# A change to a kernel

A Trainium2 kernel in raw Bass. Each change is traced through the code before it is run; then its result is given, and at the end why.

## The inputs

From the reference program:

~~~python
D_MODEL = 1024
BATCH = 1
SEQ = 256
DEPTH = 1
MEM_LEN = 256
HEAD_DIM = 64
N_HEADS = D_MODEL // HEAD_DIM
N_KV_GROUPS = 4
HEADS_PER_GROUP = N_HEADS // N_KV_GROUPS
CMP_BLOCK = 32
CMP_STRIDE = 16
SEL_BLOCK = 64
SEL_TOP_N = 16
WINDOW = 512
Q_BLOCK = 128
SEL_Q_CHUNK = 16
CONV_CH = D_MODEL
CONV_WIDTH = 31
X_HEADS = 4
X_HEAD_DIM = D_MODEL // X_HEADS
D_FF = int(math.ceil(8 * D_MODEL / 3 / 256)) * 256
REL_BUCKETS = 32
REL_MAX_DIST = 128
EPS = 1e-6
SPLIT_SIZES = (
    2 * CONV_CH,
    N_HEADS * HEAD_DIM,
    N_KV_GROUPS * HEAD_DIM,
    N_KV_GROUPS * HEAD_DIM,
    N_KV_GROUPS * HEAD_DIM,
    N_KV_GROUPS * HEAD_DIM,
    N_KV_GROUPS * HEAD_DIM,
    N_KV_GROUPS * HEAD_DIM,
    3 * N_HEADS,
    D_MODEL,
    D_MODEL,
)
N_IN = sum(SPLIT_SIZES)
SPLIT_POINTS = tuple(int(v) for v in np.cumsum(SPLIT_SIZES)[:-1])
D_MIX = D_MODEL
D_A = D_MIX // 2
D_B = D_MIX - D_A
A_GROUPS = 8
A_GROUP_DIM = D_A // A_GROUPS
CHUNK = 128
B_HEADS = 8
N_KEYS = 128
def setup_inputs(seed=0):
    out = dict(first_inputs(seed))
    for name, value in second_inputs(seed + 1).items():
        if name != "x":
            out[name + "_2"] = value
    return out
def setup_inputs(seed=0):
    import zlib
    import numpy as np
    out = dict(_drawn_inputs(seed))
    spreads = {}
    factors = {'norm_mix_g': 3.104,
     'conv_ln_g': 2.726,
     'norm_x_g': 6.649,
     'ln_v_g_2': 10.55,
     'ln_v_b_2': 9.861,
     'b_spatial_2': 10.412,
     'out_norm_a_g_2': 10.774,
     'out_norm_b_g_2': 10.305,
     'norm2_g_2': 9.936,
     'final_norm_g_2': 8.178,
     'conv_dw_b': 3.234,
     'conv_ln_b': 4.726,
     'norm_ffn_g': 4.305}
    for name, (base, spread) in spreads.items():
        noise = np.random.default_rng([zlib.crc32(name.encode()), seed]).standard_normal(out[name].shape)
        drawn = base * np.exp(spread * noise) if base else spread * noise
        out[name] = __import__('jax').numpy.asarray(drawn.astype(out[name].dtype))
    for name, factor in factors.items():
        out[name] = (out[name] * factor).astype(out[name].dtype)
    return out
~~~

## The kernel

This version passes the check below. Parts that the changes do not touch are left out, as marked.

~~~python
from contextlib import ExitStack
import math
import numpy as np
import concourse.bass as bass
from concourse import mybir
F32 = mybir.dt.float32
F32R = mybir.dt.float32r
U32 = mybir.dt.uint32
ALU = mybir.AluOpType
ACT = mybir.ActivationFunctionType
AX = mybir.AxisListType.X
P = 128
S = 256
TT = S // P
SHIFTS = 16
D = 1024
KC = D // P
RING = 4
EPS = 1e-6
NEG = -1e30
MAX_FLOOR = -1e29
G, R, HD = 4, 4, 64
NH = G * R
CONV_W = 31
CMP_BLOCK, CMP_STRIDE = 32, 16
NCMP = (S - CMP_BLOCK) // CMP_STRIDE + 1
XH, XHD = 4, 256
FC = 22
H2, HD2 = 8, 64
PH, TOPK, NK = 8, 16, 128
NEXP = 128
EARLY = NEXP // 2
TB = 4
# ... lines 34 to 40 stand in the diff
    FIRST[_name] = UNITS
    UNITS += _n
(G_MIX, G_X, G_FFN, G_FINAL, G_NORM1, G_NORM2, CONV_B, CONV_LNG, CONV_LNB, G_OUT2, G_BOTH) = range(11)
def build(nc, stream, xT_d, memT_d, cols_d, dw_d, onehot_d, relb_d, pos_d, w1_d, w2_d, ident_d, iota_d,
          lnv_d, rope_d, wsT_d, bs_d, lc_d, skT_d, fg_d, out_d):
    ctx = ExitStack()
    with ctx:
# ... lines 48 to 52 left out
        w_hi = sb("ring_hi", [P, RING, D], F32R)
        w_lo = sb("ring_lo", [P, RING, D], F32R)
        a_hi = sb("operand_hi", [P, KC, S], F32R)
        a_lo = sb("operand_lo", [P, KC, S], F32R)
# ... lines 57 to 61 left out
        cols = sb("gain_columns", [P, 11, KC])
        std = sb("std", [P, S])
# ... lines 64 to 67 left out
        mx = sb("row_max", [P, 2, 6])
        sums = sb("row_sum", [P, 2, 6])
        rinv = sb("row_scale", [P, 2, 6])
# ... lines 71 to 80 left out
        xT = at(0, KC, S)
# ... lines 82 to 112 left out
        ua, va = at(6144, TT, 512), at(7168, TT, 512)
        q2, k2, v2 = (at(8192 + 1024 * n, TT, 512) for n in range(3))
        wsT = at(11264, 8, P)
        lnv = at(12288, 2, 512)
        rope = at(13312, TT, 2, 32)
        bs = at(13440, 8)
        stat = at(13448, 32)
        qk2T = at(13824, 2, 4, S)
        lc = at(15872, TT, S)
        mix = at(16384, 2, TT, 512)
        tmpA = at(18432, TT, 512)
        tmpB = at(19456, TT, 512)
        prob2 = at(20480, 2, 512)
        pT2 = at(21504, 2, 512)
# ... lines 127 to 149 left out
        bank = [ctx.enter_context(nc.psum_tensor(f"bank{b}", [P, 512], F32)) for b in range(8)]
        bias_d = nc.dram_tensor("bias_rows", [NH, SHIFTS, 512], F32, kind="Internal")
# ... lines 152 to 154 left out
        unit_done = sem("unit_done")
        bank_free = [sem(f"bank_free{b}") for b in range(8)]
        act_seq, dve_seq, pool_seq = sem("act_seq"), sem("dve_seq"), sem("pool_seq")
        consts_in, const2_in, lnv_in = sem("consts_in"), sem("const2_in"), sem("lnv_in")
# ... lines 159 to 170 left out
        opnd_ready = sem("opnd_ready")
# ... lines 172 to 203 left out
        ln2 = sem("ln2")
        mixed = sem("mixed")
        roped = sem("roped")
        qk_t = sem("qk_t")
        s2 = sem("s2")
        s2_biased = sem("s2_biased")
        s2_exp = sem("s2_exp")
        p2t = sem("p2t")
        o2 = sem("o2")
# ... lines 213 to 222 left out
        ehid_hi = sem("ehid_hi")
        ehid_ready = sem("ehid_ready")
        fin_copy = sem("fin_copy")
        fin_out = sem("fin_out")
        fg_in = sem("fg_in")
# ... lines 228 to 234 stand in the diff
        SQUARED = [1 + KC * (k - 1) for k in range(6)]
        uses, filled, base = [0] * 8, {}, {}
        def emptied(eng, name):
            b, n = filled[name]
            eng.wait_ge(bank_free[b], n)
# ... lines 240 to 260 left out
        def _(pe):
            def take(b, name=None):
                if uses[b]:
                    pe.wait_ge(bank_free[b], uses[b])
                uses[b] += 1
                if name is not None:
                    filled[name] = (b, uses[b])
            def drained(*banks):
                for b in banks:
                    pe.wait_ge(bank_free[b], uses[b])
            def unit(u):
                pe.wait_ge(lo_ready, u + 1)
# ... lines 273 to 276 left out
            def chunk_ready(k, c):
                pe.wait_ge(opnd_ready, READY[k] - KC + c + 1)
            def project_cols(u, b, name=None, first=None):
# ... lines 280 to 282 left out
                for c in range(KC):
                    c0 = slice(c * P, (c + 1) * P)
                    if first is not None:
                        chunk_ready(first, c)
                    m = three(bank[b][:, 0:S], w_hi[:, s, c0], w_lo[:, s, c0], a_hi[:, c, :], a_lo[:, c, :],
                              c == 0, c == KC - 1)
                m.then_inc(unit_done, 1)
            def project_rows(u0, b, name, first=None):
# ... lines 291 to 310 stand in the diff
                else:
                    pe.wait_ge(opnd_ready, READY[k])
            def norm(k, b=3):
                take(b, ("norm", k))
                for c in range(KC):
                    pe.wait_ge(norm_sq, SQUARED[k] + c + 1 if k else 1)
                    m = pe.matmul(bank[b][:, 0:S], ones[:], sq[:, c, :], start=c == 0, stop=c == KC - 1)
                m.then_inc(norm_sum, 1)
# ... lines 319 to 350 left out
            drained(0)
            take(2, "kcmp")
            pe.matmul(bank[2][:, 0:G * NCMP], w2[0:HD, 0, :], cmid[0:HD, 0, :], start=True, stop=True).then_inc(cmp_o, 1)
            drained(1)
# ... lines 355 to 359 left out
            drained(*range(8))
# ... lines 361 to 402 left out
            for t in range(TT):
                t0 = slice(t * P, (t + 1) * P)
                take(4 + t, ("gates", t))
                for c in range(KC):
                    n0 = slice(c * P, c * P + 3 * NH)
# ... lines 408 to 411 left out
            m.then_inc(unit_done, 1)
# ... lines 413 to 415 left out
            drained(4, 5)
# ... lines 417 to 449 left out
            drained(4, 5, 6, 7)
            x_scores(0)
            for h in range(XH):
# ... lines 453 to 462 left out
                drained(2 + s)
# ... lines 464 to 477 left out
            def ffn_up(u, slot, b, free, first=None):
# ... lines 479 to 487 left out
                m.then_inc(unit_done, 1)
            def ffn_down(u, slot, f, par, first=False, last=False):
# ... lines 490 to 495 left out
                m.then_inc(unit_done, 1)
# ... lines 497 to 512 left out
            f = FC - 1
            u = u0 + 2 + 3 * (f - 1)
            for n in range(2):
                ffn_up(u + n, (u + n) % RING, 6 + n, uses[6 + n] + f // 2)
            for b in (4, 5, 6, 7):
                uses[b] += FC // 2
# ... lines 519 to 537 stand in the diff
                    for j in range(2):
                        c = 2 * half + j
                        for t in range(TT):
# ... lines 541 to 546 stand in the diff
                take(b, ("s2", h))
                for t in range(TT):
# ... lines 549 to 559 stand in the diff
                    for t in range(TT):
# ... lines 561 to 573 stand in the diff
                cj += 1
                take(b, ("mixT", c))
                for t in range(TT):
                    m = pe.transpose(bank[b][:, t * P:(t + 1) * P], mix[:, c // 4, t, (c % 4) * P:(c % 4 + 1) * P], ident[:])
                m.then_inc(mix_t, 1)
            operand(O_MIX2)
            for n in range(8):
                project_cols(U["wout2"] + n, 4 + cj % 4, ("wout2", n))
# ... lines 582 to 606 left out
            def expert_up(u, slot, b, free, first=None):
# ... lines 608 to 615 left out
                m.then_inc(unit_done, 1)
# ... lines 617 to 649 left out
            def expert_down(u, slot, n, par, last=False):
                pe.wait_ge(lo_ready, u + 1)
                pe.wait_ge(ehid_ready, n + 1)
                for t in range(TT):
                    t0 = slice(t * P, (t + 1) * P)
                    for half in range(2):
                        n0 = slice(half * 512, (half + 1) * 512)
# ... lines 657 to 660 left out
                m.then_inc(unit_done, 1)
# ... lines 662 to 675 left out
        def _(pool):
            pool.dma_start(hf, memT_d).then_inc(mem_in, 16)
            pool.dma_start(xT, xT_d).then_inc(x_in, 16)
            pool.dma_start(onehot[0:32], onehot_d).then_inc(onehot_in, 16)
            pool.dma_start(relb[0:32], relb_d).then_inc(onehot_in, 16)
            pool.dma_start(cols[:, 0:10, :], cols_d).then_inc(consts_in, 16)
# ... lines 682 to 690 left out
            pool.dma_start(bias_d.ap(), brow[0:NH].unsqueeze(1).to_broadcast([NH, SHIFTS, 512])).then_inc(brow_out, 16)
# ... lines 692 to 707 left out
            for p0 in range(0, P, SHIFTS):
                pool.wait_ge(unit_done, U["uconv"] + 4 + 2 * (p0 // SHIFTS))
                rows = bass.AP(bias_d, P - 1 - p0, [[511, SHIFTS], [SHIFTS * 512, NH], [1, 384]])
                pool.dma_start(bias[p0:p0 + SHIFTS, :, :], rows).then_inc(bias_in, 16)
            for hh in range(NH):
# ... lines 713 to 715 left out
                for b in range(3):
                    for t in range(TT):
                        n0, n1 = [(0, P), (P, 384)][t] if b < 2 else (t * NCMP, (t + 1) * NCMP)
                        v = prob[:, s, 384 * b + n0:384 * b + n1]
                        ins = pool.tensor_scalar(v, v, rinv[:, s, 2 * b + t:2 * b + t + 1], 1.0, ALU.mult, ALU.mult)
                ins.then_inc(scaled, 1)
            for h in range(XH):
                pool.wait_ge(xs_rinv, h + 1)
                emptied(pool, ("xs", h))
                for t in range(TT):
                    v = xprob[:, h % 2, t * S:(t + 1) * S]
                    ins = pool.tensor_scalar(v, v, rinv[:, h % 2, t:t + 1], 1.0, ALU.mult, ALU.mult)
# ... lines 728 to 747 left out
        def _(act):
# ... lines 749 to 754 left out
            def hi_to(n):
                for u in range(rounded[0], min(n, UNITS)):
                    hi(u, u % RING)
                rounded[0] = max(rounded[0], n)
            def after(ins):
                ins.then_inc(act_seq, 1)
                seq[0] += 1
                act.wait_ge(act_seq, seq[0])
# ... lines 763 to 774 left out
            def norm(k, b=3):
                act.wait_ge(norm_sum, k + 1)
                act.activation(std[:], bank[b][:, 0:S], ACT.Sqrt, bias=eps[:, 0:1]).then_inc(bank_free[b], 1)
# ... lines 778 to 795 left out
            def row_std(v, n):
                act.wait_ge(stat_ready, n)
                act.activation(v, v, ACT.Sqrt, bias=eps[:, 0:1]).then_inc(stat_std, 1)
# ... lines 799 to 831 left out
            for odd in range(2):
                r = slice(odd * HD, (odd + 1) * HD)
                k4 = bank[2][r, 0:G * NCMP].rearrange("p (a o n) -> p a o n", a=2, o=2)[:, :, odd, :]
                ins = act.activation(kcmp[r, :].rearrange("p (a n) -> p a n", a=2), k4, ACT.Copy)
            ins.then_inc(bank_free[2], 1)
# ... lines 837 to 839 left out
            def nsa_exp(hh):
                s = hh % 2
                act.wait_ge(biased, hh + 1)
                for b in range(3):
                    for t in range(TT):
                        n0, n1 = [(0, P), (P, 384)][t] if b < 2 else (t * NCMP, (t + 1) * NCMP)
                        v = prob[:, s, 384 * b + n0:384 * b + n1]
                        k = 2 * b + t
                        ins = act.activation(v, v, ACT.Exp, bias=mx[:, s, k:k + 1], accum_out=sums[:, s, k:k + 1])
                ins.then_inc(exped, 1)
# ... lines 850 to 858 left out
            def gate_copy(n):
                act.wait_ge(unit_done, U["gattn"] + n + 1)
                dst = gatt[:, n, :] if n < KC else gcon[:, n - KC, :]
                act.activation(dst, bank[5][:, 0:S], ACT.Copy).then_inc(bank_free[5], 1)
# ... lines 863 to 880 left out
            act.activation(std[:], bank[1][:, 0:S], ACT.Sqrt, bias=eps[:, 0:1]).then_inc(bank_free[1], 1)
            for c in range(KC):
                act.wait_ge(conv_ln, c + 1)
                act.activation(sq[:, c, :], hf[:, c, :], ACT.Silu, bias=cols[:, CONV_LNB, c:c + 1]).then_inc(conv_act, 1)
# ... lines 885 to 890 left out
            def x_exp(h):
# ... lines 892 to 895 left out
                for t in range(TT):
                    ins = act.activation(xprob[:, s, t * S:(t + 1) * S], bank[s][:, t * S:(t + 1) * S], ACT.Exp,
                                         bias=mx[:, s, t:t + 1], accum_out=sums[:, s, t:t + 1])
                ins.then_inc(bank_free[s], 1)
            hi_to(U["xo"] + RING - 1)
            x_exp(0)
            for h in range(XH):
# ... lines 903 to 909 left out
                for k in range(2):
# ... lines 911 to 913 left out
                    act.activation(a_hi[:, c, :], bank[b][:, 0:S], ACT.Copy).then_inc(opnd_hi, 1)
# ... lines 915 to 925 left out
            n0 = base["ffn"]
# ... lines 927 to 930 left out
            with act.Fori(0, 5) as i:
                for k in range(4):
                    u, par = u0 + 2 + 3 * k, (k + 1) % 2
                    hi(i * 12 + (u + 3), (u + 3) % RING)
                    ffn_silu(par, i * 2 + (n0[2 * par] + 1 + (k + 1) // 2))
                    hi(i * 12 + (u + 4), (u + 4) % RING)
                    ffn_hi(par, i * 4 + (k + 1))
                    hi(i * 12 + (u + 5), (u + 5) % RING)
            f = FC - 1
            u = u0 + 2 + 3 * (f - 1)
            rounded[0] = u + 3
            hi_to(u + RING)
# ... lines 943 to 949 stand in the diff
                    squares(c)
            scaled_operand(O_2, G_BOTH)
            pcol, pcolq = stat[:, 24:26], stat[:, 26:28]
# ... lines 953 to 977 stand in the diff
                for t in range(TT):
                    v = prob2[:, s, t * S:(t + 1) * S]
                    ins = act.activation(v, v, ACT.Exp, bias=mx[:, s, t:t + 1], accum_out=sums[:, s, t:t + 1])
                ins.then_inc(s2_exp, 1)
            exp2(0)
            for h in range(H2):
                s = h % 2
                if h + 1 < H2:
                    exp2(h + 1)
                act.wait_ge(p2t, h + 1)
# ... lines 988 to 993 stand in the diff
                b, _ = filled[("mixT", c)]
                act.activation(a_hi[:, c, :], bank[b][:, 0:S], ACT.Copy, scale=cols[:, G_OUT2, c:c + 1]).then_inc(opnd_hi, 1)
            residual_squares("wout2")
            scaled_operand(O_PEER, G_NORM2)
            rcol = sums[:, 1, 0:TT]
# ... lines 999 to 1013 left out
            def early_gelu(i, k):
                u = u0 + k
                hi(i * RING + (u + 3), (u + 3) % RING)
                act.wait_ge(unit_done, i * RING + (u + 1))
                tile = wall[:, bass.ds(i * RING + k, 1), :].rearrange("p a t -> p (a t)")
                act.activation(tile, bank[4 + k % 2][:, 0:S], ACT.Gelu_apprx_tanh).then_inc(bank_free[4 + k % 2], 1)
# ... lines 1020 to 1034 left out
            def late_gelu(i, k):
                u = u0 + k
                hi(i * RING + (u + 3), (u + 3) % RING)
                act.wait_ge(unit_done, i * RING + (u + 1))
                tile = wall[:, bass.ds(i * RING + (EARLY + k), 1), :].rearrange("p a t -> p (a t)")
                act.activation(tile, bank[4 + k % 2][:, 0:S], ACT.Gelu_apprx_tanh).then_inc(bank_free[4 + k % 2], 1)
# ... lines 1041 to 1052 left out
            def down(i, k):
                n = i * RING + k
                act.wait_ge(unit_done, n + u0)
# ... lines 1056 to 1068 left out
            for n in range(NEXP - RING, NEXP - 1):
                act.wait_ge(unit_done, u0 + n)
# ... lines 1071 to 1076 left out
        def _(dve):
            split_done, seq = [0], [0]
# ... lines 1079 to 1082 left out
            def lo_to(n):
                for u in range(split_done[0], min(n, UNITS)):
                    lo(u, u % RING)
                split_done[0] = max(split_done[0], n)
            def after(ins):
                ins.then_inc(dve_seq, 1)
                seq[0] += 1
                dve.wait_ge(dve_seq, seq[0])
            def from_unit(u):
                lo_to(u + RING)
                dve.wait_ge(unit_done, u + 1)
            def rstd(b_name):
                emptied(dve, b_name)
                after(dve.reciprocal(std[:], std[:]))
# ... lines 1097 to 1101 left out
            def scaled_rest(k, gain):
                lo_to(FIRST_USE[k] + RING - 1)
                for c in range(KC):
                    dve.wait_ge(opnd_hi, KC * k + c + 1)
                    dve.scalar_tensor_tensor(a_lo[:, c, :], xT[:, c, :], cols[:, gain, c:c + 1], a_hi[:, c, :].bitcast(F32),
                                             ALU.mult, ALU.subtract).then_inc(opnd_ready, 1)
            def operand_rest(k, source):
                lo_to(FIRST_USE[k] + RING - 1)
                h0 = KC * k
                for c in range(KC):
                    dve.wait_ge(opnd_hi, h0 + c + 1)
                    dve.tensor_tensor(a_lo[:, c, :], source(c), a_hi[:, c, :].bitcast(F32), ALU.subtract)\
                       .then_inc(opnd_ready, 1)
# ... lines 1115 to 1140 left out
            def tap(n):
# ... lines 1142 to 1144 left out
                if k == 0:
                    ins = dve.tensor_scalar(cacc[:, c, :], v, w, cols[:, CONV_B, c:c + 1], ALU.mult, ALU.add)
                else:
                    dve.wait_ge(taps, n - 1)
                    ins = dve.scalar_tensor_tensor(cacc[:, c, :], v, w, cacc[:, c, :], ALU.mult, ALU.add)
# ... lines 1150 to 1162 left out
            def nsa_bias(hh):
# ... lines 1164 to 1167 left out
                for b in range(2):
                    for t in range(TT):
                        n0, n1 = ((0, P), (P, 384))[t]
                        ins = dve.tensor_tensor_reduce(prob[:, s, 384 * b + n0:384 * b + n1], bank[b][:, n0:n1],
# ... lines 1172 to 1174 left out
                for t in range(TT):
                    j0 = CMP_BLOCK - 1 + P * (1 - t)
                    ins = dve.tensor_tensor_reduce(prob[:, s, 768 + t * NCMP:768 + (t + 1) * NCMP],
# ... lines 1178 to 1228 left out
            dve.tensor_tensor(hf, cacc, cacc, ALU.mult).then_inc(conv_cent, 1)
# ... lines 1230 to 1237 left out
            for j in range(KC):
                from_unit(U["pw"] + j) if j < KC - 1 else (lo_to(U["wout"] + RING - 1), dve.wait_ge(unit_done, U["wout"]))
                b, _ = filled[("pw", j)]
                dve.tensor_tensor(cacc[:, j, :], bank[b][:, 0:S], gcon[:, j, :], ALU.mult).then_inc(bank_free[b], 1)
# ... lines 1242 to 1244 left out
                dve.tensor_tensor(hf[:, j, :], cacc[:, j, :], qT[:, j, :], ALU.add).then_inc(y_ready, 1)
# ... lines 1246 to 1254 left out
            def x_max(h):
# ... lines 1256 to 1258 left out
                dve.tensor_scalar(mx[:, s, 0:TT], mx[:, s, 0:TT], -1.0, None, ALU.mult).then_inc(xs_max, 1)
            lo_to(U["xo"] + RING - 1)
            x_max(0)
            for h in range(XH):
# ... lines 1263 to 1268 left out
                dve.reciprocal(rinv[:, s, 0:TT], sums[:, s, 0:TT]).then_inc(xs_rinv, 1)
# ... lines 1270 to 1278 left out
            u0, n0 = U["ffn"], base["ffn"]
            def ffn_pre(u, par):
                dve.wait_ge(unit_done, u + 1)
                dve.tensor_tensor(act2[:, par, :], bank[4 + 2 * par][:, 0:S], std[:], ALU.mult)\
                   .then_inc(bank_free[4 + 2 * par], 1)
            def ffn_gate(u, par, f, n):
                dve.wait_ge(unit_done, u + 2)
# ... lines 1286 to 1289 left out
                dve.tensor_tensor(act2[:, par, :], gate[:, par, :], act2[:, par, :], ALU.mult).then_inc(ffn_prod, 1)
# ... lines 1291 to 1308 left out
            f = FC - 1
            u = u0 + 2 + 3 * (f - 1)
            split_done[0] = u + 3
            lo_to(u + RING)
            ffn_pre(u, 1)
# ... lines 1314 to 1321 stand in the diff
            for b in range(4):
                emptied(dve, ("ffn", b))
            scaled_rest(O_2, G_BOTH)
            pcol, pcolq = stat[:, 24:26], stat[:, 26:28]
            dve.wait_ge(col_sum, 1)
            after(dve.tensor_scalar(pcol, bank[6][:, 0:2 * TT:2], EPS, EPS * EPS, ALU.mult, ALU.add))
            b, _ = filled[("cols", N_2)]
            dve.tensor_tensor(pcol, bank[6][:, 1:2 * TT:2], pcol, ALU.add).then_inc(bank_free[b], 1)
            emptied(dve, ("cols", N_2))
            dve.tensor_copy(stat[:, 28:30], pcol).then_inc(col_std, 1)
            dve.wait_ge(col_std, 2)
# ... lines 1333 to 1353 stand in the diff
            for t in range(TT):
                after(dve.tensor_scalar(va[:, t, :], va[:, t, :], stat[:, 2 * t:2 * t + 1], stat[:, 2 * t + 1:2 * t + 2],
# ... lines 1356 to 1418 stand in the diff
                                                   ALU.add, stat[:, 4 + 2 * k + t:5 + 2 * k + t]))
            dve.tensor_copy(stat[:, 20:21], stat[:, 7:8]).then_inc(stat_ready, 1)
            dve.wait_ge(stat_std, 2)
            after(dve.reciprocal(stat[:, 4:8], stat[:, 4:8]))
            for k in range(2):
                for t in range(TT):
                    dve.tensor_scalar(mix[:, k, t, :], mix[:, k, t, :], stat[:, 4 + 2 * k + t:5 + 2 * k + t], None, ALU.mult)\
                       .then_inc(mix_ready, 1)
            for c in range(KC):
                dve.wait_ge(opnd_hi, KC * O_MIX2 + c + 1)
                b, _ = filled[("mixT", c)]
                dve.scalar_tensor_tensor(a_lo[:, c, :], bank[b][:, 0:S], cols[:, G_OUT2, c:c + 1], a_hi[:, c, :].bitcast(F32),
                                         ALU.mult, ALU.subtract).then_inc(bank_free[b], 1)
# ... lines 1432 to 1436 left out
            dve.reciprocal(rcol, rcol).then_inc(col_std, 1)
# ... lines 1438 to 1443 left out
            for n in range(2 * PH * TT):
                hp, t = n // TT, n % TT
                if n == 4:
                    normed(N_PEER, G_NORM2, hf)
                if n == 2 * PH:
                    operand_rest(O_EXP, lambda c: hf[:, c, :])
                lo_to(U["wq2"] + n + RING - 1)
# ... lines 1451 to 1458 stand in the diff
                after(dve.tensor_tensor(cand[:, t * PH:(t + 1) * PH, :, :], val[:, t, :, 0, :].unsqueeze(3).to_broadcast([P, PH, TOPK, TOPK]),
                                        val[:, t, :, 1, :].unsqueeze(2).to_broadcast([P, PH, TOPK, TOPK]), ALU.add))
            for n in range(TT * PH):
                early_lo(2)
                top16(cand[:, n, :, :].rearrange("p a b -> p (a b)"), cval[:, n, :], cidx[:, n, :], rest)
            dve.tensor_tensor(pick[:, 2, :, :].rearrange("p t (h k) -> p (t h) k", k=TOPK), cval,
                              cval[:, :, 0:1].to_broadcast([P, TT * PH, TOPK]), ALU.subtract).then_inc(c_sub, 1)
# ... lines 1466 to 1490 left out
            def build_hots(n, token, half, q):
# ... lines 1492 to 1496 left out
                dve.tensor_tensor(hot[:, q, :, :], routeT[:, 1, tokens].unsqueeze(2).to_broadcast([P, TB, P]),
                                  iota_k[:].unsqueeze(1).to_broadcast([P, TB, P]), ALU.is_equal).then_inc(hot_built, 1)
            def weighted(n, token, half, q):
# ... lines 1500 to 1502 left out
                dve.tensor_tensor(v, w, v, ALU.mult).then_inc(bank_free[6 + q], 1)
# ... lines 1504 to 1521 left out
            def hidden_lo(n, par):
                dve.wait_ge(ehid_hi, n + 1)
                dve.tensor_tensor(h_lo[:, par, :], wall[:, bass.ds(n, 1), :].rearrange("p a t -> p (a t)"),
                                  h_hi[:, par, :].bitcast(F32), ALU.subtract).then_inc(ehid_ready, 1)
# ... lines 1526 to 1551 left out
            dve.wait_ge(unit_done, UNITS)
# ... lines 1553 to 1562 left out
            for t in range(TT):
                dve.scalar_tensor_tensor(fin[:, t, :], fin[:, t, :], sums[:, 0, t:t + 1], fg, ALU.mult, ALU.mult).then_inc(fin_out, 1)
# ... lines 1565 to 1567 left out
def r_units(w):
    return w.reshape(4, 2, P, 512).transpose(0, 2, 1, 3).reshape(4, P, D)
# ... lines 1570 to 1576 left out
def kernel(**inputs):
# ... lines 1578 to 1591 left out
    ffn = [fa[0], fb[0]]
    for f in range(1, FC):
        ffn += [fa[f], fb[f], fd[f - 1]]
    ffn.append(fd[FC - 1])
    w2i = a["w_in_2"][0]
    eu = a["expert_u_2"][0].reshape(NEXP, P, KC, P).transpose(0, 3, 2, 1).reshape(NEXP, P, D)
    ev = a["expert_v_2"][0].reshape(NEXP, P, D)
    stream = np.concatenate([
        c_units(xkv[:, :D]), r_units(xkv[:, D:D + 512]), r_units(xkv[:, D + 512:]), c_units(wkc), c_units(wvc),
# ... lines 1601 to 1607 stand in the diff
        a["conv_dw_b"][0], a["conv_ln_g"][0], a["conv_ln_b"][0],
        np.concatenate([a["out_norm_a_g_2"][0], a["out_norm_b_g_2"][0]]))], axis=1)
    onehot = np.zeros((32, 512), np.float32)
    m = np.arange(S)
    onehot[distance_buckets()[S - 1 - m], m] = 1.0
    q, k = np.arange(S)[:, None], np.arange(S)[None, :]
    seen = (np.abs(q - k) <= 64).astype(int) + ((q - k) % 4 == 0) + ((q - k) % 16 == 0)
    lc = np.where(seen > 0, np.log(np.maximum(seen, 1)), NEG).astype(np.float32).reshape(TT, P, S).transpose(1, 0, 2)
    inv = (1.0 / (np.float32(10000.0) ** (np.arange(0, HD2, 2, dtype=np.float32) / np.float32(HD2)))).astype(np.float32)
    ang = np.arange(S, dtype=np.float32)[:, None] * inv[None, :]
    rope = np.stack([np.cos(ang), np.sin(ang)], axis=1).astype(np.float32).reshape(TT, P, 2, 32).transpose(1, 0, 2, 3)
    host = {
# ... lines 1620 to 1622 left out
        "ident": np.eye(P, dtype=np.float32), "iota": np.tile(np.arange(P, dtype=np.float32), (P, 1)),
# ... lines 1624 to 1636 left out
~~~

## The check

Each version is built for the chip and then run in the instruction-level simulator with its race detector on. The run must end, and the outputs must be finite and agree with the reference within bounds. A version can fail by a data race, a semaphore race, a deadlock, NaN or inf, wrong values, a read of memory that it has not written, or a refusal by the build. The simulator fills memory that was never written with NaN and refuses most reads of bytes that still belong to an earlier tile.

## Change 1, to the kernel above

~~~diff
--- before.py
+++ after.py
@@ -34,7 +34,7 @@
 BLOCKS = S // TB
 STAGES = [("xk", 8), ("xv", 8), ("kc", 2), ("vc", 2), ("uconv", 16), ("q", 8), ("ks", 2), ("kw", 2), ("gates", 1), ("v", 4),
           ("gattn", 8), ("gconv", 8), ("pw", 8), ("wout", 8), ("xq", 8), ("xo", 8),
-          ("ffn", 3 * FC), ("ua", 4), ("va", 4), ("q2", 4), ("k2", 4), ("v2", 4), ("wout2", 8),
+          ("ffn", 3 * FC), ("va", 4), ("q2", 4), ("k2", 4), ("v2", 4), ("ua", 4), ("wout2", 8),
           ("wq2", 2 * PH), ("expert_u", NEXP), ("expert_v", NEXP)]
 FIRST, UNITS = {}, 0
 for _name, _n in STAGES:
@@ -228,7 +228,7 @@
         stored = sem("stored")
         U = FIRST
         (O_MEM, O_MIX, O_CONV, O_Y, O_X, O_XO, O_FFN, O_2, O_MIX2, O_PEER, O_EXP) = range(11)
-        FIRST_USE = [U[n] for n in ("xk", "kc", "pw", "wout", "xq", "xo", "ffn", "ua", "wout2", "wq2", "expert_u")]
+        FIRST_USE = [U[n] for n in ("xk", "kc", "pw", "wout", "xq", "xo", "ffn", "va", "wout2", "wq2", "expert_u")]
         FROM_PSUM = (O_XO, O_MIX2)
         READY = [KC * (k + 1 - sum(f < k for f in FROM_PSUM)) for k in range(11)]
         (N_MIX, N_X, N_FFN, N_2, N_PEER) = range(5)
@@ -291,20 +291,22 @@
                 for t in range(TT):
                     take(b + t, (name, t))
                 for j in range(4):
-                    s = (u0 + j) % RING
-                    unit(u0 + j)
-                    for k in range(2):
-                        c = 2 * j + k
-                        if first is not None:
-                            chunk_ready(first, c)
-                        n0 = slice(k * 512, (k + 1) * 512)
-                        for t in range(TT):
-                            t0 = slice(t * P, (t + 1) * P)
-                            o = bank[b + t][:, :]
-                            pe.matmul(o, a_hi[:, c, t0], w_hi[:, s, n0], start=c == 0, stop=False)
-                            pe.matmul(o, a_hi[:, c, t0], w_lo[:, s, n0], start=False, stop=False)
-                            m = pe.matmul(o, a_lo[:, c, t0], w_hi[:, s, n0], start=False, stop=c == KC - 1)
-                    m.then_inc(unit_done, 1)
+                    row_unit(u0, j, b, first)
+            def row_unit(u0, j, b, first=None):
+                s = (u0 + j) % RING
+                unit(u0 + j)
+                for k in range(2):
+                    c = 2 * j + k
+                    if first is not None:
+                        chunk_ready(first, c)
+                    n0 = slice(k * 512, (k + 1) * 512)
+                    for t in range(TT):
+                        t0 = slice(t * P, (t + 1) * P)
+                        o = bank[b + t][:, :]
+                        pe.matmul(o, a_hi[:, c, t0], w_hi[:, s, n0], start=c == 0, stop=False)
+                        pe.matmul(o, a_hi[:, c, t0], w_lo[:, s, n0], start=False, stop=False)
+                        m = pe.matmul(o, a_lo[:, c, t0], w_hi[:, s, n0], start=False, stop=c == KC - 1)
+                m.then_inc(unit_done, 1)
             def operand(k):
                 if k in FROM_PSUM:
                     drained(4, 5, 6, 7)
@@ -519,19 +521,11 @@
             ffn_down(u + 2, (u + 2) % RING, f - 1, (f - 1) % 2)
             ffn_down(u + 3, (u + 3) % RING, f, f % 2, last=True)
             norm_cols(N_2, 6)
-            for n, name in enumerate(("ua", "va", "q2", "k2", "v2")):
-                project_rows(U[name], 2 * (n % 2), name, O_2 if n == 0 else None)
-                if n == 0:
-                    norm(N_2, 7)
-            pe.wait_ge(ln2, TT)
-            pe.wait_ge(const2_in, 96)
-            for t in range(TT):
-                take(4 + t, ("mixed", t))
-                for g in range(8):
-                    m = pe.matmul(bank[4 + t][:, g * 64:(g + 1) * 64], wsT[:, g, :], va[:, t, g * 64:(g + 1) * 64],
-                                  start=True, stop=True)
-                m.then_inc(mixed, 1)
-            for n in range(2):
+            project_rows(U["va"], 0, "va", O_2)
+            norm(N_2, 7)
+            project_rows(U["q2"], 2, "q2")
+            project_rows(U["k2"], 0, "k2")
+            def rotated_transposes(n):
                 pe.wait_ge(roped, n + 1)
                 for half in range(2):
                     take(6 + half, ("qk", n, half))
@@ -541,6 +535,9 @@
                             src = (q2, k2)[n][:, t, c * P:(c + 1) * P]
                             m = pe.transpose(bank[6 + half][:, j * S + t * P:j * S + (t + 1) * P], src, ident[:])
                     m.then_inc(qk_t, 1)
+            rotated_transposes(0)
+            project_rows(U["v2"], 4, "v2")
+            rotated_transposes(1)
             drained(0, 1, 6, 7)
             def scores2(h):
                 r, c, b = slice((h % 2) * HD2, (h % 2 + 1) * HD2), h // 2, h % 2
@@ -549,11 +546,34 @@
                     m = pe.matmul(bank[b][:, t * S:(t + 1) * S], qk2T[r, 0, c, t * P:(t + 1) * P], qk2T[r, 1, c, :],
                                   start=True, stop=True)
                 m.then_inc(s2, 1)
+            def values2(h):
+                s = h % 2
+                emptied(pe, ("p2t", h))
+                take(4 + s, ("o2", h))
+                for t in range(TT):
+                    for kt in range(2):
+                        m = pe.matmul(bank[4 + s][:, t * HD2:(t + 1) * HD2], pT2[:, s, kt * S + t * P:kt * S + (t + 1) * P],
+                                      v2[:, kt, h * HD2:(h + 1) * HD2], start=kt == 0, stop=kt == 1)
+                m.then_inc(o2, 1)
             scores2(0)
             for h in range(H2):
+                s = h % 2
                 if h + 1 < H2:
                     scores2(h + 1)
-                s = h % 2
+                if h == 0:
+                    for t in range(TT):
+                        take(6 + t, ("ua", t))
+                if h < 4:
+                    row_unit(U["ua"], h, 6)
+                if h == 6:
+                    pe.wait_ge(ln2, TT)
+                    pe.wait_ge(const2_in, 96)
+                    for t in range(TT):
+                        take(6 + t, ("mixed", t))
+                        for g in range(8):
+                            m = pe.matmul(bank[6 + t][:, g * 64:(g + 1) * 64], wsT[:, g, :], va[:, t, g * 64:(g + 1) * 64],
+                                          start=True, stop=True)
+                        m.then_inc(mixed, 1)
                 pe.wait_ge(s2_exp, h + 1)
                 take(2 + s, ("p2t", h))
                 for kt in range(2):
@@ -561,13 +581,9 @@
                         m = pe.transpose(bank[2 + s][:, kt * S + t * P:kt * S + (t + 1) * P],
                                          prob2[:, s, t * S + kt * P:t * S + (kt + 1) * P], ident[:])
                 m.then_inc(p2t, 1)
-                drained(2 + s)
-                take(4 + s, ("o2", h))
-                for t in range(TT):
-                    for kt in range(2):
-                        m = pe.matmul(bank[4 + s][:, t * HD2:(t + 1) * HD2], pT2[:, s, kt * S + t * P:kt * S + (t + 1) * P],
-                                      v2[:, kt, h * HD2:(h + 1) * HD2], start=kt == 0, stop=kt == 1)
-                m.then_inc(o2, 1)
+                if h:
+                    values2(h - 1)
+            values2(H2 - 1)
             pe.wait_ge(mix_ready, 2 * TT)
             for c in range(KC):
                 b = 4 + cj % 4
@@ -943,7 +959,7 @@
             ffn_silu(1, n0[2] + 1 + f // 2)
             hi_to(u + 1 + RING)
             ffn_hi(1, f)
-            hi_to(U["ua"] + RING - 1)
+            hi_to(U["va"] + RING - 1)
             for b in range(4):
                 emptied(act, ("ffn", b))
                 for c in (2 * b, 2 * b + 1):
@@ -953,25 +969,26 @@
             act.wait_ge(col_sum, 1)
             act.wait_ge(col_std, 1)
             act.activation(pcol, pcol, ACT.Sqrt).then_inc(col_std, 1)
-            hi_to(U["ua"] + RING)
-            norm(N_2, 7)
             act.wait_ge(col_std, 4)
             def copy_scaled(name, dst, col, func=ACT.Copy):
                 from_unit(U[name] + 3)
                 for t in range(TT):
                     b, _ = filled[(name, t)]
                     act.activation(dst[:, t, :], bank[b][:, :], func, scale=col[:, t:t + 1]).then_inc(bank_free[b], 1)
-            copy_scaled("ua", ua, pcol, ACT.Gelu_apprx_tanh)
             copy_scaled("va", va, pcol, ACT.Gelu_apprx_tanh)
+            norm(N_2, 7)
+            row_std(stat[:, 0:4].rearrange("p (t a) -> p t a", a=2)[:, :, 1], TT)
             copy_scaled("q2", q2, pcolq)
-            row_std(stat[:, 0:4].rearrange("p (t a) -> p t a", a=2)[:, :, 1], TT)
             copy_scaled("k2", k2, pcol)
-            copy_scaled("v2", v2, pcol)
-            for n in range(2):
+            def rotated_copies(n):
                 for half in range(2):
                     act.wait_ge(qk_t, 2 * n + half + 1)
                     act.activation(qk2T[:, n, 2 * half:2 * half + 2, :].rearrange("p a b -> p (a b)"), bank[6 + half][:, :],
                                    ACT.Copy).then_inc(bank_free[6 + half], 1)
+            rotated_copies(0)
+            copy_scaled("v2", v2, pcol)
+            rotated_copies(1)
+            hi_to(U["ua"] + RING)
             def exp2(h):
                 s = h % 2
                 act.wait_ge(s2_biased, h + 1)
@@ -988,6 +1005,10 @@
                 if h >= 2:
                     act.wait_ge(o2, h - 1)
                 act.activation(pT2[:, s, :], bank[2 + s][:, :], ACT.Copy).then_inc(bank_free[2 + s], 1)
+                if h < 4:
+                    hi_to(U["ua"] + h + 1 + RING)
+                if h == 4:
+                    copy_scaled("ua", ua, pcol, ACT.Gelu_apprx_tanh)
             row_std(stat[:, 4:8], TT + 1)
             for c in range(KC):
                 act.wait_ge(mix_t, c + 1)
@@ -1314,8 +1335,8 @@
             ffn_gate(u, 1, f, n0[3] + 1 + f // 2)
             lo_to(u + 1 + RING)
             hidden_rest(1, hid_hi, hid_ready, FC)
-            lo_to(U["ua"] + RING - 1)
-            dve.wait_ge(unit_done, U["ua"])
+            lo_to(U["va"] + RING - 1)
+            dve.wait_ge(unit_done, U["va"])
             for b in range(4):
                 v = xT[:, 2 * b:2 * b + 2, :].rearrange("p a b -> p (a b)")
                 dve.tensor_tensor(v, v, bank[b][:, :], ALU.add).then_inc(bank_free[b], 1)
@@ -1333,21 +1354,14 @@
             dve.reciprocal(pcol, pcol).then_inc(col_std, 1)
             dve.wait_ge(col_std, 3)
             dve.tensor_scalar(pcolq, pcol, HD2 ** -0.5, None, ALU.mult).then_inc(col_std, 1)
-            lo_to(U["ua"] + RING)
-            rstd(("norm", N_2))
-            for c in range(KC):
-                dve.wait_ge(opnd_ready, READY[O_2] - KC + c + 1)
-                dve.scalar_tensor_tensor(xT[:, c, :], xT[:, c, :], cols[:, G_FINAL, c:c + 1], std[:], ALU.mult, ALU.mult)
-            lo_to(U["va"] + RING)
-            dve.wait_ge(unit_done, U["va"] + 1)
-            lo_to(U["q2"] + RING - 1)
-            dve.wait_ge(const2_in, 96)
+            for j in range(4):
+                lo_to(U["va"] + j + RING)
             dve.wait_ge(lnv_in, 32)
             for t in range(TT):
                 emptied(dve, ("va", t))
                 after(dve.bn_stats(stat[:, 8 + 6 * t:14 + 6 * t], va[:, t, :]))
                 dve.bn_aggr(stat[:, 2 * t:2 * t + 2], stat[:, 8 + 6 * t:14 + 6 * t]).then_inc(stat_ready, 1)
-            lo_to(U["q2"] + RING)
+            lo_to(U["q2"] + 1 + RING)
             var = stat[:, 0:4].rearrange("p (t a) -> p t a", a=2)[:, :, 1]
             dve.wait_ge(stat_std, 1)
             after(dve.reciprocal(var, var))
@@ -1356,63 +1370,79 @@
                                         ALU.subtract, ALU.mult))
                 after(dve.tensor_tensor(va[:, t, :], va[:, t, :], lnv[:, 0, :], ALU.mult))
                 dve.tensor_tensor(va[:, t, :], va[:, t, :], lnv[:, 1, :], ALU.add).then_inc(ln2, 1)
-                lo_to(U["q2"] + RING + 1 + t)
-            for n, (name, rows) in enumerate((("q2", q2), ("k2", k2))):
-                for j in range(4):
-                    lo_to(U[name] + j + RING)
-                for t in range(TT):
-                    emptied(dve, (name, t))
-                    x3 = rows[:, t, :].rearrange("p (a b) -> p a b", b=32)
-                    xh = rows[:, t, :].rearrange("p (h a b) -> p h a b", a=2, b=32)
-                    ca = tmpA[:, t, :].rearrange("p (h a b) -> p h a b", a=2, b=32)
-                    sa = tmpB[:, t, :].rearrange("p (h a b) -> p h a b", a=2, b=32)
-                    for k, dst in enumerate((tmpA, tmpB)):
-                        ins = dve.tensor_tensor(dst[:, t, :].rearrange("p (a b) -> p a b", b=32), x3,
-                                                rope[:, t, k, :].unsqueeze(1).to_broadcast([P, 16, 32]), ALU.mult)
+                lo_to(U["q2"] + 2 + t + RING)
+            dve.wait_ge(const2_in, 96)
+            def rotate(name, rows, t):
+                emptied(dve, (name, t))
+                x3 = rows[:, t, :].rearrange("p (a b) -> p a b", b=32)
+                xh = rows[:, t, :].rearrange("p (h a b) -> p h a b", a=2, b=32)
+                ca = tmpA[:, t, :].rearrange("p (h a b) -> p h a b", a=2, b=32)
+                sa = tmpB[:, t, :].rearrange("p (h a b) -> p h a b", a=2, b=32)
+                for k, dst in enumerate((tmpA, tmpB)):
+                    ins = dve.tensor_tensor(dst[:, t, :].rearrange("p (a b) -> p a b", b=32), x3,
+                                            rope[:, t, k, :].unsqueeze(1).to_broadcast([P, 16, 32]), ALU.mult)
+                after(ins)
+                after(dve.tensor_tensor(xh[:, :, 0, :], ca[:, :, 0, :], sa[:, :, 1, :], ALU.subtract))
+                ins = dve.tensor_tensor(xh[:, :, 1, :], ca[:, :, 1, :], sa[:, :, 0, :], ALU.add)
+                if t == 0:
                     after(ins)
-                    after(dve.tensor_tensor(xh[:, :, 0, :], ca[:, :, 0, :], sa[:, :, 1, :], ALU.subtract))
-                    ins = dve.tensor_tensor(xh[:, :, 1, :], ca[:, :, 1, :], sa[:, :, 0, :], ALU.add)
-                    if t == 0:
-                        after(ins)
-                ins.then_inc(roped, 1)
-            for j in range(4):
-                lo_to(U["v2"] + j + RING)
-            lo_to(U["wout2"] + RING - 1)
+                else:
+                    ins.then_inc(roped, 1)
+            for name, rows, beside in (("q2", q2, "k2"), ("k2", k2, "v2")):
+                lo_to(U[beside] + RING)
+                rotate(name, rows, 0)
+                lo_to(U[beside] + 1 + RING)
+                rotate(name, rows, 1)
+                lo_to(U[beside] + 2 + RING)
+                lo_to(U[beside] + 3 + RING)
+            lo_to(U["ua"] + RING)
+            def bias2(h):
+                s = h % 2
+                dve.wait_ge(s2, h + 1)
+                if h >= 2:
+                    dve.wait_ge(p2t, h - 1)
+                for t in range(TT):
+                    ins = dve.tensor_tensor_reduce(prob2[:, s, t * S:(t + 1) * S], bank[s][:, t * S:(t + 1) * S], lc[:, t, :],
+                                                   1.0, -3e38, ALU.add, ALU.max, mx[:, s, t:t + 1])
+                ins.then_inc(bank_free[s], 1)
+                emptied(dve, ("s2", h))
+                dve.tensor_scalar(mx[:, s, 0:TT], mx[:, s, 0:TT], -1.0, None, ALU.mult).then_inc(s2_biased, 1)
+            def values_scaled(h):
+                s = h % 2
+                after(dve.reciprocal(rinv[:, s, 0:TT], sums[:, s, 0:TT]))
+                dve.wait_ge(o2, h + 1)
+                for t in range(TT):
+                    ins = dve.tensor_scalar(mix[:, 1, t, h * HD2:(h + 1) * HD2], bank[4 + s][:, t * HD2:(t + 1) * HD2],
+                                            rinv[:, s, t:t + 1], None, ALU.mult)
+                ins.then_inc(bank_free[4 + s], 1)
+                emptied(dve, ("o2", h))
+            def residual_scaled(first, last):
+                for c in range(first, last):
+                    dve.scalar_tensor_tensor(xT[:, c, :], xT[:, c, :], cols[:, G_FINAL, c:c + 1], std[:], ALU.mult, ALU.mult)
+            bias2(0)
+            for h in range(H2):
+                if h + 1 < H2:
+                    bias2(h + 1)
+                if h:
+                    dve.wait_ge(s2_exp, h)
+                    values_scaled(h - 1)
+                if h < 4:
+                    lo_to(U["ua"] + h + 1 + RING)
+                if h == 0:
+                    rstd(("norm", N_2))
+                elif h < 5:
+                    residual_scaled(2 * (h - 1), 2 * h)
             for t in range(TT):
                 emptied(dve, ("ua", t))
                 dve.wait_ge(mixed, t + 1)
                 for g in range(8):
                     g0 = slice(g * 64, (g + 1) * 64)
-                    ins = dve.scalar_tensor_tensor(mix[:, 0, t, g0], bank[4 + t][:, g0], bs[:, g:g + 1], ua[:, t, g0],
+                    ins = dve.scalar_tensor_tensor(mix[:, 0, t, g0], bank[6 + t][:, g0], bs[:, g:g + 1], ua[:, t, g0],
                                                    ALU.add, ALU.mult)
-                ins.then_inc(bank_free[4 + t], 1)
-            def bias2(h):
-                s = h % 2
-                dve.wait_ge(s2, h + 1)
-                if h >= 2:
-                    dve.wait_ge(p2t, h - 1)
-                for t in range(TT):
-                    ins = dve.tensor_tensor_reduce(prob2[:, s, t * S:(t + 1) * S], bank[s][:, t * S:(t + 1) * S], lc[:, t, :],
-                                                   1.0, -3e38, ALU.add, ALU.max, mx[:, s, t:t + 1])
-                ins.then_inc(bank_free[s], 1)
-                emptied(dve, ("s2", h))
-                dve.tensor_scalar(mx[:, s, 0:TT], mx[:, s, 0:TT], -1.0, None, ALU.mult).then_inc(s2_biased, 1)
-            bias2(0)
-            for h in range(H2):
-                s = h % 2
-                if h + 1 < H2:
-                    bias2(h + 1)
-                dve.wait_ge(s2_exp, h + 1)
-                after(dve.reciprocal(rinv[:, s, 0:TT], sums[:, s, 0:TT]))
-                dve.wait_ge(o2, h + 1)
-                for t in range(TT):
-                    ins = dve.tensor_scalar(mix[:, 1, t, h * HD2:(h + 1) * HD2], bank[4 + s][:, t * HD2:(t + 1) * HD2],
-                                            rinv[:, s, t:t + 1], None, ALU.mult)
-                ins.then_inc(bank_free[4 + s], 1)
-            for t in range(TT):
+                ins.then_inc(bank_free[6 + t], 1)
                 emptied(dve, ("mixed", t))
-            for h in (H2 - 2, H2 - 1):
-                emptied(dve, ("o2", h))
+            dve.wait_ge(s2_exp, H2)
+            values_scaled(H2 - 1)
             for k in range(2):
                 for t in range(TT):
                     after(dve.tensor_tensor_reduce(tmpA[:, 0, :], mix[:, k, t, :], mix[:, k, t, :], 1.0 / 512, 0.0, ALU.mult,
@@ -1451,8 +1481,10 @@
                 emptied(dve, ("sk", hp))
                 top16(sc[:, t, hp, :], val[:, t, hp // 2, hp % 2, :], idx[:, t, hp // 2, hp % 2, :], rest[:, 0:NK])
             end = U["expert_u"] + EARLY - 1
+            paced = [0]
             def early_lo(k):
-                lo_to(min(split_done[0] + k, end))
+                paced[0] += 1
+                lo_to(min(split_done[0] + (k if paced[0] % 2 else 1), end))
             after(dve.tensor_copy(idxf, idx))
             early_lo(2)
             for t in range(TT):
@@ -1601,7 +1633,7 @@
         c_units(glu), c_units(wq[:, feats]), c_units(wks), c_units(wkw), c_units(gates),
         r_units(np.concatenate([wvs, wvw], axis=1)), c_units(wga[:, feats]), c_units(wgc[:, feats]),
         c_units(a["conv_pw_w"][0][:, feats]), c_units(a["w_out"][0][feats]), c_units(a["xq_w"][0]), c_units(a["xo_w"][0]),
-        np.stack(ffn)] + [r_units(w2i[:, 512 * n:512 * (n + 1)]) for n in range(5)] + [
+        np.stack(ffn)] + [r_units(w2i[:, 512 * n:512 * (n + 1)]) for n in (1, 2, 3, 4, 0)] + [
         c_units(a["w_out_2"][0]), c_units(a["w_query_2"][0]), eu, ev])
     cols = np.stack([chunks(v)[:, :, 0] for v in (
         a["norm_mix_g"][0], a["norm_x_g"][0], a["norm_ffn_g"][0], a["final_norm_g"], a["norm1_g_2"][0], a["norm2_g_2"][0],
~~~

### Trace

1. The hunks in order.
   - STAGES: order becomes va, q2, k2, v2, ua. FIRST_USE for O_2 becomes "va".
   - PE: `row_unit` is split out. va goes to banks 0/1, norm to 7, q2 to 2/3, k2 to 0/1, v2 to 4/5, and the rotated transposes to 6/7.
   - PE head loop: ua units for h<4 into banks 6/7, "mixed" at h=6 in 6/7, and `values2(h-1)` one head late.
   - ACT: order becomes va, norm, row_std, q2, k2, rotated copies, v2, rotated copies. ua is copied at h=4.
   - DVE: new `lo_to` pacing, `rotate`, `bias2`, `values_scaled(h-1)`, `residual_scaled`, "mixed" read from bank 6+t, `early_lo` pacing.
   - Host: stream order (1, 2, 3, 4, 0).

2. Stream order. The columns of `w_in_2` are 0=ua, 1=va, 2=q2, 3=k2, 4=v2. Order (1,2,3,4,0) equals the new STAGES order, and four units each keeps the totals. This closes.

3. Does the weight ring lock up? Let V=U["va"], so q2=V+4, k2=V+8, v2=V+12, ua=V+16.
   - First trip: DVE has lo through V+2, then V+6. ACT `from_unit(V+3)` rounds through V+6 and waits for unit V+3, which has its lo.
   - DVE increments stat_ready before `lo_to(V+9)`, and ACT's row_std needs only that. ACT then rounds through V+10.
   - Middle: roped 1 comes after lo V+12, which needs unit V+8. PE has lo V+10 by then. Transposes(0) proceed, ACT's rotated copies free 6/7, and ACT rounds V+15 onward.
   - Last: `hi_to(U["ua"] + RING)` gives V+19 and DVE `lo_to` matches it. In the heads, lo V+20 needs hi V+20, which ACT issues after p2t 1, and PE reaches p2t 1 without DVE's next step. No cycle is visible.

4. PSUM takes. Bank 6 serves cols, qk(0), qk(1), ua, mixed. Each take waits for every earlier release: DVE for cols, ACT for the qk copies, ACT at h=4 for ua, and DVE for mixed. PE takes mixed at h=6. ACT's h=4 copy needs p2t 5, which PE gives at h=4, so nothing blocks. Bank 4 goes v2, then o2.

5. Does `values2(0)` read `v2[:, 1, :]` before its copy, given that it takes only bank 4? PE has waited for s2_exp, incremented by an ACT instruction issued after the v2 copies. The Trainium skill states that ScalarE's queue is strict FIFO. The bank 6/7 drain also follows those copies. Closed.

6. The removed `opnd_ready` wait before xT is scaled in place. DVE's a_lo reads precede opnd_ready, then PE va, unit_done, ACT's va copy, and `emptied(dve, ("va", t))`. The squares precede norm_sum, whose bank DVE waits on in `rstd`. That closes the hazard. `std` is rewritten only at N_PEER, after the heads.

7. Rotation scratch. `rotate(name, rows, 0)` ends with `after`, and t=1 uses the other t of tmpA/tmpB. The next name's t=0 waits several times before t=1 is reused. const2_in is waited for before rope, and lnv_in before lnv. The pool lines that load const2 are left out, so they cannot be judged.

8. Head-loop slots, all `s = h % 2`. The delay changes which heads overlap.
   - prob2: `bias2(h+1)` waits `p2t` ≥ h, so head h-1's transposes are done. Closed.
   - mx: head h-1's exp precedes its p2t. Closed.
   - pT2: ACT's copy for h waits o2 ≥ h-1, which is `values2(h-2)`. Closed.
   - o2 bank: the take waits for DVE's release. Closed.
   - sums remains.

9. Can ACT overwrite sums for head h-1 before DVE reads it? The writer is `exp2`: `act.wait_ge(s2_biased, h + 1)`, then `accum_out=sums[:, s, t:t + 1]`. The reader is `values_scaled`: `after(dve.reciprocal(rinv[:, s, 0:TT], sums[:, s, 0:TT]))`.
   - DVE at h=0: bias2(1) makes s2_biased 2, and no values are scaled.
   - DVE at h=1: `bias2(h + 1)` is bias2(2), making s2_biased 3. Next comes `dve.wait_ge(s2_exp, h)` with 1, then values_scaled(0), reading sums[:, 0].
   - ACT at h=1: `exp2(h + 1)` is exp2(2). Its one wait is s2_biased ≥ 3, and it writes sums[:, 0].
   - The increment to 3 comes before DVE's reciprocal in DVE's program, so ACT may write the slot while or before DVE reads it. DVE's wait of s2_exp ≥ 1 is satisfied by exp2(0) and does not order exp2(2).

10. Could another chain order the pair? Before exp2(2), ACT has p2t 1 and the pT2 copy of head 0, then `hi_to(U["ua"] + 1 + RING)`, which rests on unit_done and the stream. None depends on values_scaled(0). PE's scores2(2) needs bias2(0)'s release only. The o2 release of head 0 feeds PE only at values2(2), later. Nothing orders them. In the old loop, bias2(h+2) came after DVE's reciprocal for head h, which protected the slot.

11. Middle and last trips. At h=4, bias2(5) releases exp2(5) into sums[:, 1] while values_scaled(3) reads sums[:, 1]. At h=6, bias2(7) releases exp2(7) against values_scaled(5). At h=7 there is no bias2(8), so values_scaled(6) is safe, and so is the final head 7. Heads 0 to 5 are exposed.

12. Remaining places. In the tail, `emptied(dve, ("mixed", t))` and the o2 waits inside `values_scaled` cover mix before the reduction. `early_lo` only paces within `end`. Neither shows another fault.

13. Weighing. The ring and banks hold. The unordered sums accesses exist on every schedule from h=1 on, and the race detector would meet them before any output comparison. Overwritten sums could also give wrong values, but that comes later. The forecast is a data race on `sums` between ACT's exp2(h+1) and DVE's reciprocal for head h-1.

Verdict before the run: it fails with a data race (chance of passing: 4 in 100).

### Result

The version failed with a data race.

~~~text
RaceCondition: Single-core race (core 0)
WRITE(row_sum) without proper synchronization with prior op READ(row_sum) which is DVE instruction #992, but this WRITE is only synchronized with DVE instructions through #991.
Prior Instruction I-9812 : DVE Reciprocal wait:S[s2_exp]>=1 out=[dt.float32@row_scale_set:[[12, 128], [1, 2]]] in=[dt.float32@row_sum_set:[[12, 128], [1, 2]]]  update:S[dve_seq]++1
Current Instruction I-7558 : ACT Activation wait:S[s2_biased]>=3 out=[dt.float32@arena_set+20480:[[32768, 128], [1, 256]], dt.float32@row_sum_set:[[12, 128], [1, 1]]] in=[dt.float32@arena_set+20480:[[32768, 128], [1, 256]], dt.float32@row_max_set:[[12, 128], [1, 1]], 1, 0] func=ActivationFunctionType.Exp 
~~~

## Trying a fix

Step 9 found this fault: the write to `row_sum` is `exp2(2)` under `s2_biased` >= 3, and the read, #992, is head 0's reciprocal under `s2_exp` >= 1. The reciprocal must finish before `bias2(h + 1)` releases that exponential; only the reciprocal needs moving, not the scaling.

~~~diff
--- before.py
+++ after.py
@@ -1408,7 +1408,10 @@
                 emptied(dve, ("s2", h))
                 dve.tensor_scalar(mx[:, s, 0:TT], mx[:, s, 0:TT], -1.0, None, ALU.mult).then_inc(s2_biased, 1)
+            def sums_inverted(h):
+                s = h % 2
+                dve.wait_ge(s2_exp, h + 1)
+                after(dve.reciprocal(rinv[:, s, 0:TT], sums[:, s, 0:TT]))
             def values_scaled(h):
                 s = h % 2
-                after(dve.reciprocal(rinv[:, s, 0:TT], sums[:, s, 0:TT]))
                 dve.wait_ge(o2, h + 1)
                 for t in range(TT):
@@ -1422,8 +1425,9 @@
             bias2(0)
             for h in range(H2):
+                if h:
+                    sums_inverted(h - 1)
                 if h + 1 < H2:
                     bias2(h + 1)
                 if h:
-                    dve.wait_ge(s2_exp, h)
                     values_scaled(h - 1)
                 if h < 4:
@@ -1442,5 +1446,5 @@
                 ins.then_inc(bank_free[6 + t], 1)
                 emptied(dve, ("mixed", t))
-            dve.wait_ge(s2_exp, H2)
+            sums_inverted(H2 - 1)
             values_scaled(H2 - 1)
             for k in range(2):
~~~

On every trip the reciprocal now completes, through `after`, before `bias2(h + 1)` raises `s2_biased`, so the next write to that `sums` slot is ordered behind it. No cycle appears: `exp2(h - 1)` was released two trips earlier, and `bias2(h + 1)` already needed the transposes that follow it. `rinv` is free, because the previous scaling of its slot ended with `emptied`. The remaining risk is a second fault in the new ring pacing or its left-out lines. Chance of passing: 88 in 100.

The patched version passed the check.

The run confirms that the detector accepts the `sums` pair and that the outputs agree; the patched version was not run on a chip. The patch cures the fault, and `exp2(h + 1)` gives up its overlap with head h-1's reciprocal. "On every trip" is false: `if h:` leaves trip 0 without one, and trip 7 has no `bias2(8)` to order. "Two trips earlier" fails for trip 1, since `bias2(0)` releases `exp2(0)` before the loop. For heads 0 and 1, `rinv` has no previous scaling in this loop. The check found no other fault.

## Why change 1 failed

A semaphore orders only what precedes its increment; the rule comes from the code and the message. In the old loop the reciprocal of head h came before `bias2(h + 2)`, which protected the slot.

The Trainium skill's architecture overview says engines run independently and unsynchronised access to one memory is a real hazard. A chip could therefore divide head 0 by head 2's sum if DVE were late. How often that would happen was not measured.

The trace in hindsight. The forecast before the first run was right. Step 9 decided it by comparing the increment of `s2_biased` with the position of the reciprocal. Step 10 ruled out another ordering chain, and step 11's count holds: heads 6 and 7 have no exp two heads later. The failing run confirms the pair for head 0 only; the later heads follow from the code. Its message settles nothing about the ring or the banks, but the patched version keeps those lines and passed the check. Step 7 left the const2 loads unjudged, and step 3 used the unprinted `hi`, `lo` and ACT `from_unit` bodies.

To carry over. When a consumer is delayed in a loop that reuses slots, check that each slot read completes before some increment on which the slot's next writer waits, directly or through a chain of waits, including small side outputs such as accumulated sums.
